# A change to a kernel

A Trainium2 kernel in raw Bass. Each change is traced through the code before it is run; then its result is given, and at the end why.

## The inputs

From the reference program:

~~~python
D_MODEL = 1024
BATCH = 1
SEQ = 512
DEPTH = 2
D_NSA = 512
D_LRU = 512
D_CONV = 512
D_MIX = D_NSA + D_LRU + D_CONV
HEAD_DIM = 64
N_HEADS = D_NSA // HEAD_DIM
N_KV = 2
N_REP = N_HEADS // N_KV
KV_W = N_KV * HEAD_DIM
L_CMP = 32
S_CMP = 16
CMP_HIDDEN = 256
L_SLC = 64
K_SEL = 16
WINDOW = 512
Q_BLOCK = 128
N_BRANCH = 3
ROPE_THETA = 10000.0
LRU_BLOCKS = 8
LRU_BLOCK_W = D_LRU // LRU_BLOCKS
LRU_CONV = 4
LRU_C = 8.0
CONV_K = 31
EPS = 1e-6
NEG = -1e30
FORCE = 1e4
COL_SIZES = (D_NSA, KV_W, KV_W, KV_W, KV_W, KV_W, KV_W, N_HEADS * N_BRANCH,
             D_NSA, D_LRU, D_LRU, D_CONV, D_CONV, D_CONV)
N_IN = D_NSA * 2 + KV_W * 6 + N_HEADS * N_BRANCH + D_LRU * 2 + D_CONV * 3
GRID_W = 64
MEM_LEN = 256
NEG_2 = -1e30
A_HEADS = 8
A_KV_HEADS = 2
B_HEADS = 8
B_KV_HEADS = 2
B_WINDOW = 128
C_HEADS = 8
C_Q_RANK = 256
C_KV_RANK = 128
C_NOPE = 64
C_ROPE = 32
C_V = 64
D_HEADS = 8
D_WIN_R = 8
D_WIN_C = 16
X_HEADS = 4
X_HEAD_DIM = 128
IN_AB = sum(AB_SIZES)
def setup_inputs(seed=0):
    out = dict(first_inputs(seed))
    for name, value in second_inputs(seed + 1).items():
        if name != "x":
            out[name + "_2"] = value
    return out
def setup_inputs(seed=0):
    import zlib
    import numpy as np
    out = dict(_drawn_inputs(seed))
    spreads = {}
    factors = {'norm_g': 3.485,
     'b_gate': 8.0,
     'cmp_pos': 8.0,
     'lru_b_a': 8.0,
     'lru_b_i': 8.0,
     'conv_dw_b': 3.587,
     'conv_ln_g': 6.511,
     'conv_ln_b': 7.163,
     'g_mix_2': 3.475,
     'g_qa_2': 8.0,
     'g_ka_2': 8.0,
     'sink_b_2': 64.0,
     'g_cq_2': 8.0,
     'g_ckv_2': 8.0,
     'rpb_d_2': 6.407,
     'g_xq_2': 7.287,
     'g_mem_2': 4.42}
    for name, (base, spread) in spreads.items():
        noise = np.random.default_rng([zlib.crc32(name.encode()), seed]).standard_normal(out[name].shape)
        drawn = base * np.exp(spread * noise) if base else spread * noise
        out[name] = __import__('jax').numpy.asarray(drawn.astype(out[name].dtype))
    for name, factor in factors.items():
        out[name] = (out[name] * factor).astype(out[name].dtype)
    return out
~~~

## The kernel

This version passes the check below. Parts that the changes do not touch are left out, as marked.

~~~python
from contextlib import ExitStack
import numpy as np
import concourse.bass as bass
from concourse import mybir
F32 = mybir.dt.float32
F32R = mybir.dt.float32r
I32 = mybir.dt.int32
ALU = mybir.AluOpType
ACT = mybir.ActivationFunctionType
AX = mybir.AxisListType
P = 128
T = 512
NT = T // P
D = 1024
DC = D // P
LAYERS = 2
HD = 64
# ... lines 18 to 21 left out
CONV_K = 31
# ... lines 23 to 32 left out
RAW_RING = 7
SPLIT_RING = 4
# ... lines 35 to 49 stand in the diff
HEAD_KINDS = ("q", "z_nsa", "qn", "qr")
class Strip:
    def __init__(self, part, kind, idx, weight, layer, col, chunks, operand, width=P, cols=T, twice=False, stat=None):
        self.part, self.kind, self.idx, self.weight, self.layer = part, kind, idx, weight, layer
        self.col, self.width, self.chunks, self.operand, self.cols = col, width, chunks, operand, cols
# ... lines 55 to 57 left out
        if kind in HEAD_KINDS:
            first = col - P * idx + HD * idx
            self.columns = np.concatenate([np.arange(first, first + HD), np.arange(first + 4 * HD, first + 5 * HD)])
class Piece:
    def __init__(self, at, k, m, w, strip):
        self.at, self.k, self.m, self.w, self.strip = at, k, m, w, strip
        self.whole = strip.whole
        self.pool = not self.whole and not (strip.part[0] in ("XK", "XV") and k)
def plan():
    strips = []
    def add(*a, **k):
# ... lines 69 to 75 stand in the diff
             ("z_nsa", 0), ("z_nsa", 1), ("z_nsa", 2), ("z_nsa", 3)]
        for kind, *i in b:
            if kind == "c":
                add(("B", l), "cmp1", tuple(i), "cmp_w1", (l, i[0]), P * i[1], 16, ("cmp", l, i[0]), cols=2 * N_CMP)
            elif kind == "d":
# ... lines 81 to 86 stand in the diff
            add(("OUT", l), "resid", c, "w_out", l, P * c, 12, ("mix", l), stat=("h1", l + 1) if l + 1 < LAYERS else ("h2", 0))
    for l in range(LAYERS):
# ... lines 89 to 120 left out
        for half in range(2):
# ... lines 122 to 128 left out
    at, pieces = 0, []
    for n, s in enumerate(strips):
        s.n, s.pieces = n, []
# ... lines 132 to 138 left out
def part_range(strips, part):
    ns = [s.n for s in strips if s.part == part]
    return range(ns[0], ns[-1] + 1)
# ... lines 142 to 149 left out
PARAM_AT = {}
# ... lines 151 to 166 left out
def build(nc, stream, x_in, mem_in, pos_in, par_in, const_in, extra_in, lruw_in, bias_in, out, counts):
    STRIPS, PIECES, _ = plan()
    new = {}
    first_pass = counts is None
    with ExitStack() as ctx:
# ... lines 172 to 178 left out
        def mark(topic, key=None, by=1):
            seen = new.setdefault(topic, {})
            seen["#"] = seen.get("#", 0) + by
            assert key is None or key not in seen, (topic, key)
            if key is not None:
                seen[key] = seen["#"]
            return sem(topic), by
        def after(topic, key=None):
            if key is None:
                return sem(topic), new[topic]["#"]
            if first_pass:
                return sem(topic), 1
            return sem(topic), counts[topic][key]
# ... lines 192 to 206 left out
        ybuf = sb("ybuf", [P, 12, T])
# ... lines 208 to 213 left out
        PAD = CONV_K - 1
        CONV_W = 4 * (PAD + T)
# ... lines 216 to 222 stand in the diff
        bank = [ctx.enter_context(nc.psum_tensor(f"bank{i}", [P, T], F32)) for i in range(8)]
        def C(name):
            a, w = CONST_AT[name]
            return consts[:, a:a + w]
        def PR(name, l=0, i=0, w=1):
            a, _ = PARAM_AT[(name, l)]
            return par[:, a + i:a + i + w]
# ... lines 230 to 253 left out
        def tiles(part):
# ... lines 255 to 281 left out
            elif kind in ("A2", "B2", "C2", "D2"):
                half = part[1]
                heads = range(8) if kind in ("A2", "B2") else range(4)
                for j in range(len(heads) // 2):
                    for i in range(NT):
                        for r in range(2):
# ... lines 288 to 312 left out
                            out.append(dict(q=q, k=k, nk=nk, mask=mask, scale=scale, sink=sink, gate=None, pv=pv,
                                            size=2, pos=r, width=HD, y=ybuf[:, yc, qs], chunks=[yc]))
# ... lines 315 to 337 left out
        u_lru, xc, lr, li, la, gb = tmp(0, T + 3), temp[:, T + 8:2 * T + 8], temp[:, 2 * T + 8:3 * T + 8], \
# ... lines 339 to 342 left out
        vraw = [tmp(4), tmp(5)]
        cmpf = temp[:, 6 * T:6 * T + 1024]
        hid = temp[:, 8 * T:8 * T + 124].rearrange("p (c n) -> p c n", c=2)
        vcr = temp[:, 8 * T + 124:8 * T + 186]
        kcr = temp[:, 8 * T + 186:8 * T + 248]
# ... lines 348 to 353 stand in the diff
        upb, actf = tmp(2), tmp(3)
        mstd = tmp(5, MEM)
# ... lines 356 to 371 left out
        UNITS = []
# ... lines 373 to 424 left out
        for i, step in enumerate(PROGRAM):
            if step[0] == "attend":
                FOLLOWS[step[1]] = next(part_range(STRIPS, st[1])[0] for st in PROGRAM[i:] if st[0] == "strips")
        TURNS = [s.n for s in STRIPS if s.kind in ("v_s", "v_w", "v", "vd", "ukv", "xv")]
# ... lines 429 to 451 stand in the diff
                PROGRAM[i] = ("end", ENDS)
                ENDS += 1
        def split_topic(p):
            return "weights_split_pool" if PIECES[p].pool else "weights_split"
        SLOT_OF, BEFORE_IN_SLOT, used = {}, {}, [None] * SPLIT_RING
        for p, q in enumerate(PIECES):
            if not q.whole:
# ... lines 459 to 464 stand in the diff
            return temp[:, (6 * T + MEM * h):(6 * T + MEM * h + MEM)]
        def mixed(name, k):
            return ybuf[:, mixed_chunk(name, k), :]
        def mixed_chunk(name, k):
            if name[0] == "mix":
                return (4, 0, 8)[k // 4] + k % 4
            return (k + 4) % 8 if name == ("mix2", 1) else k
        def extras(part):
            ex = {}
            def at(i, *stage):
                ex.setdefault(i, []).append(stage)
# ... lines 476 to 493 stand in the diff
                for k in range(4):
                    at(4 + k, "split", ("mix2", 0), k)
                for j in range(3):
                    at(8 * (j + 1) + 8, "split", ("mix2", 0), 4 + j)
# ... lines 498 to 542 left out
        def sums(t):
            at = 136 + t["size"] * (t["g"] % (SUMS // t["size"]))
# ... lines 545 to 571 left out
        def _(sp):
            sp.dma_start(par[:, :], par_in).then_inc(*mark("par_in", 0, 16))
            def load(p):
                q = PIECES[p]
                at, m, w = q.at, q.m, q.w
                if p >= RAW_RING:
                    last = p - RAW_RING
# ... lines 579 to 588 left out
            sp.dma_start(ybuf[:, 1, :].bitcast(I32), pos_in.partition_broadcast(P)).then_inc(*mark("pos_in", 0, 16))
            for p in range(STRIPS[2].pieces[0], len(PIECES)):
                load(p)
            for c in range(DC):
                sp.wait_ge(*after("y_out", c))
                sp.dma_start(out[P * c:P * c + P, :], ybuf[:, c, :]).then_inc(*mark("stored", c, 16))
            sp.wait_ge(*after("stored"))
        @block.tensor
        def _(pe):
# ... lines 598 to 601 left out
            def factor_sum(name):
                _, total, nt, at, _, _, _ = sums_of(name)
                if name == ("h1", 0):
                    pe.wait_ge(*after("const_in", 0))
                pe.wait_ge(*after("squares_added", (name, DC - 1)))
# ... lines 607 to 611 left out
            def factor_spread(name):
# ... lines 613 to 617 left out
                if name == ("h2", 0):
                    r = sums_of(("first", 0))[5]
# ... lines 620 to 631 stand in the diff
                    else:
                        pe.wait_ge(*after(split_topic(p), p))
                    for k in range(k0, k0 + m):
                        if k in between:
                            between[k]()
                        if fresh and s.operand[0] == "cmp":
                            pe.wait_ge(*after("cmp_blocks", s.operand[1:]))
                        elif fresh and s.operand[0] == "hid":
                            pe.wait_ge(*after("cmp_silu", (s.operand[1:], k)))
                        elif fresh:
                            pe.wait_ge(*after("operand", (s.operand, k)))
                        cols = slice((k - k0) * w, (k - k0) * w + w)
                        if s.whole:
                            ins = pe.matmul(dst, w_raw[:, p % RAW_RING, cols], whole_operand(s.operand, k), start=(k == 0), stop=(k == s.chunks - 1))
                        else:
                            j = SLOT_OF[p]
                            ins = three(dst, (w_hi[:, j, cols], w_lo[:, j, cols]), operand(s.operand, k), k == 0, k == s.chunks - 1)
                    ins.then_inc(*mark("weights_used", p))
            def side(n):
# ... lines 651 to 655 left out
                if s.n in TURNS:
                    src, _ = turn_src(s)
                    pe.wait_ge(*after("strip_taken", n))
# ... lines 659 to 663 left out
                if s.kind == "cmp2" and s.idx == 1:
                    pe.wait_ge(*after("strip_taken", n))
# ... lines 666 to 722 left out
            def attend(part):
                ts, between = ATT[part], extras(part)
                def scores(pair):
                    for t in pair:
# ... lines 727 to 733 stand in the diff
                            if x == 1:
                                ins.then_inc(*mark("scores", t["a"]))
                def turn(t):
# ... lines 737 to 739 left out
                        pe.wait_ge(*after("probs_copied", a - 2))
                    for b, (_, rows) in enumerate(t["pv"]):
# ... lines 742 to 750 stand in the diff
                                    stop=(branch == branches - 1 and last))
                    if last:
                        ins.then_inc(*mark("values", a))
# ... lines 754 to 761 stand in the diff
                            for t in pair:
                                value(t, b)
# ... lines 764 to 768 left out
                for i in range(len(ts) + OUT_LAG + 1):
                    if i % 2 == 0:
# ... lines 771 to 773 left out
                        if TURN_LAG <= s < len(pairs) + TURN_LAG:
                            for t in pairs[s - TURN_LAG]:
# ... lines 776 to 785 stand in the diff
                    ins.then_inc(*mark(kind, l))
                elif kind in ("ln_spread", "ln_spread_factor"):
                    pe.wait_ge(*after("ln_mean" if kind == "ln_spread" else "ln_factor", l))
                    f = LN_MEAN if kind == "ln_spread" else LN_R
# ... lines 790 to 794 left out
            def pe_end(k):
                pe.drain().then_inc(*mark("part_ended_pe", ("P", k)))
                pe.wait_ge(*after("part_ended_act", ("A", k)))
                pe.wait_ge(*after("part_ended", ("D", k)))
            seen = set()
            for step in PROGRAM:
                kind = step[0]
                if kind == "strips":
                    rng = part_range(STRIPS, step[1])
                    name = FACTOR.get(step[1])
                    for n in rng:
                        between = {}
                        if name is not None and n == rng[0] + 1:
                            between = {0: lambda: factor_sum(name), 3 * STRIPS[n].chunks // 4: lambda: factor_spread(name)}
# ... lines 809 to 820 left out
        def _(act):
            state = {"split": 0}
            def split_to(p_end):
                while state["split"] <= min(p_end, len(PIECES) - 1):
                    p = state["split"]
                    state["split"] += 1
                    if PIECES[p].whole:
                        continue
                    m, w, j = PIECES[p].m, PIECES[p].w, SLOT_OF[p]
                    act.wait_ge(*after(f"weights_in{p % RAW_RING}", p))
                    if BEFORE_IN_SLOT[p] is not None:
                        act.wait_ge(*after("weights_used", BEFORE_IN_SLOT[p]))
                    act.activation(w_hi[:, j, 0:m * w], w_raw[:, p % RAW_RING, 0:m * w], ACT.Copy
                                   ).then_inc(*mark("weights_high", p))
# ... lines 835 to 841 left out
            def norm(name, g, l, last):
                if name in LAST_USE:
                    act.wait_ge(*after("weights_used", last_of(LAST_USE[name])))
                for c in range(DC):
# ... lines 846 to 851 left out
                    else:
                        act.wait_ge(*after("strip_taken", SOURCE[name][c]))
# ... lines 854 to 866 left out
                act.wait_ge(*after("factor_spread", name))
                act.activation(mstd if name[0] == "mem" else rstd[:, :], bank[7][:, 0:P * nt], ACT.Copy).then_inc(*mark("factor_in", name))
# ... lines 869 to 876 stand in the diff
                    act.wait_ge(*after("strip_taken", n))
                    act.activation(gb, gb, ACT.Sigmoid).then_inc(*mark("glu_sig", n))
                elif k == "g":
                    act.wait_ge(*after("strip_taken", n))
                    act.activation(gsb, gsb, ACT.Sigmoid, bias=PR("b_gate", s.layer)[0:24, :]).then_inc(*mark("gates_sig", s.layer))
                elif k in ("qn", "kn", "cq", "ckv"):
                    act.wait_ge(*after("strip_taken", n))
# ... lines 884 to 886 left out
                elif k == "cmp1":
                    kv, c = s.idx
                    act.wait_ge(*after("strip_taken", n))
                    act.activation(hid[:, c, :], hid[:, c, :], ACT.Silu).then_inc(*mark("cmp_silu", (s.layer, c)))
                elif k == "pw2":
                    act.wait_ge(*after("strip_taken", n))
                    high(("mix", s.layer), 8 + s.idx, mixed(("mix", s.layer), 8 + s.idx))
                elif k == "resid" and s.stat is not None:
                    act.wait_ge(*after("strip_taken", n))
                    if s.stat == ("h2", 0):
                        x = x_t[:, s.idx, :]
                        square(("first", 0), s.idx, x)
                        act.wait_ge(*after("squares", (("first", 0), s.idx)))
                        act.activation(x, x, ACT.Copy, scale=PR("final_g", 0, s.idx)).then_inc(*mark("x_gained", s.idx))
# ... lines 901 to 908 left out
                elif k == "cmp2" and s.idx == 0:
                    act.wait_ge(*after("strip_taken", n))
                    act.activation(kc_hi[:, :, 0:N_CMP], kcr.rearrange("p (g n) -> p g n", g=2), ACT.Copy
                                   ).then_inc(*mark("kc_high", s.layer[0]))
                elif k in ("qd", "kd", "xq", "xk"):
                    act.wait_ge(*after("strip_taken", n))
# ... lines 915 to 944 left out
            def roped(n):
                s = STRIPS[n]
                for u in s.units:
                    dst = UNITS[u][1]
                    if isinstance(dst, int):
                        rows = 96 if s.kind == "uq" else P
                        act.wait_ge(*after("roped", u))
                        act.activation(side_hi[0:rows, dst, :], rr[0:rows, :], ACT.Copy).then_inc(*mark("roped_high", u))
# ... lines 953 to 955 left out
            def late(n):
# ... lines 957 to 961 left out
                if s.kind == "u_lru":
                    l, c = s.layer, s.idx
                    act.wait_ge(*after("lru_b2", (l, c)))
                    act.activation(lr, lr, ACT.Sqrt).then_inc(*mark("lru_root", (l, c)))
            def attend(part):
                ts, between = ATT[part], extras(part)
# ... lines 968 to 977 left out
                def copy(t):
                    a = t["a"]
                    act.wait_ge(*after("probs_turned", a))
                    if a >= PT_RING:
                        act.wait_ge(*after("values", a - PT_RING))
# ... lines 983 to 999 stand in the diff
                elif kind == "ln_silu":
                    act.wait_ge(*after("ln_scaled", (l, c)))
                    act.activation(acc[:, c, :], acc[:, c, :], ACT.Silu, scale=PR("ln_g", l, c), bias=PR("ln_b", l, c)
# ... lines 1003 to 1006 left out
            def split(name, k):
                g = Y_GROUP.get((name, mixed_chunk(name, k)))
                if g is not None:
                    act.wait_ge(*after("outputs_taken", g))
                high(name, k, mixed(name, k))
            def load_bias(half):
                act.dma_start(bias_t.rearrange("p h a b -> p (h a b)"), bias_in[half]).then_inc(*mark("bias_in", half, 16))
            def sines():
                act.wait_ge(*after("angles", 0))
                act.activation(sin_t[:, :], ybuf[:, 2, :], ACT.Sin).then_inc(*mark("sines", 0))
                act.activation(cos_t[:, :], ybuf[:, 3, :], ACT.Sin).then_inc(*mark("sines", 1))
            def act_end(k):
                act.drain().then_inc(*mark("part_ended_act", ("A", k)))
# ... lines 1020 to 1080 left out
        def _(dve):
            state = {"split": 0}
            def settle(ins):
                ins.then_inc(*mark("dve_step"))
                dve.wait_ge(*after("dve_step"))
            def split_to(p_end):
                while state["split"] <= min(p_end, len(PIECES) - 1):
                    p = state["split"]
                    state["split"] += 1
                    if PIECES[p].whole or PIECES[p].pool:
                        continue
                    n, j = PIECES[p].m * PIECES[p].w, SLOT_OF[p]
                    dve.wait_ge(*after("weights_high", p))
                    dve.tensor_tensor(w_lo[:, j, 0:n], w_raw[:, p % RAW_RING, 0:n], w_hi[:, j, 0:n].bitcast(F32), ALU.subtract
                                      ).then_inc(*mark("weights_split", p))
# ... lines 1096 to 1121 left out
            def factor(name):
                _, _, nt, at, v, r, t = sums_of(name)
                r1 = sums_of(("first", 0))[5]
                if name == ("h2", 0):
                    factor(("first", 0))
                    dve.wait_ge(*after("factor", ("first", 0)))
# ... lines 1128 to 1132 left out
                else:
                    dve.tensor_scalar(v, bank[7][:, at:at + nt], 1.0 / D, EPS, ALU.mult, ALU.add).then_inc(*mark("mean_square", name))
# ... lines 1135 to 1144 left out
            def scaled(n, dst, rows=P, factor=None):
                s = STRIPS[n]
                f = rstd if factor is None else factor
                return dve.tensor_tensor(dst, bank[n % 2][0:rows, 0:s.cols], f[0:rows, 0:s.cols], ALU.mult)
            def evac(n):
                s = STRIPS[n]
# ... lines 1151 to 1158 stand in the diff
                    scaled(n, u_lru[:, LRU_K - 1:]).then_inc(*mark("strip_taken", n))
                    dve.wait_ge(*after("strip_taken", n))
                    w = lambda j: PR("lru_conv_w", l, 4 * c + j)
                    settle(dve.tensor_scalar(xc, u_lru[:, 0:T], w(0), PR("lru_conv_b", l, c), ALU.mult, ALU.add))
# ... lines 1163 to 1167 left out
                elif k == "glu_b":
                    scaled(n, gb).then_inc(*mark("strip_taken", n))
                elif k == "glu_a":
                    l, c = s.layer, s.idx
                    u = u_conv[:, c, PAD:]
                    scaled(n, u).then_inc(*mark("strip_taken", n))
                    dve.wait_ge(*after("strip_taken", n))
# ... lines 1175 to 1177 left out
                elif k in ("q", "k_s", "k_w", "k_c", "qr", "kr", "krope"):
                    rows = 96 if k == "krope" else P
                    scaled(n, raw[n % 2][0:rows, :], rows).then_inc(*mark("strip_taken", n))
                elif k == "uq":
                    dve.tensor_copy(raw[n % 2][0:96, :], src[0:96, :]).then_inc(*mark("strip_taken", n))
                elif k in ("v_s", "v_w", "v", "vd"):
                    scaled(n, turn_src(s)[0]).then_inc(*mark("strip_taken", n))
                elif k == "v_c":
                    scaled(n, vcb).then_inc(*mark("strip_taken", n))
                elif k == "g":
                    scaled(n, gsb, 24).then_inc(*mark("strip_taken", n))
                elif k in ("qn", "kn", "cq", "ckv"):
                    scaled(n, HN(n)).then_inc(*mark("strip_taken", n))
                elif k == "cmp1":
                    dve.tensor_copy(hid[:, s.idx[1], :], src[:, 0:62]).then_inc(*mark("strip_taken", n))
                elif k == "cmp2":
                    l = s.layer[0]
                    if s.idx == 0:
                        dve.tensor_copy(kcr, src[:, 0:62]).then_inc(*mark("strip_taken", n))
# ... lines 1197 to 1204 left out
                        dve.tensor_copy(vcr, src[:, 0:62]).then_inc(*mark("strip_taken", n))
                elif k == "pw2":
                    c = 8 + s.idx
                    dve.tensor_tensor(ybuf[:, c, :], src[:, :], ybuf[:, c, :], ALU.mult).then_inc(*mark("strip_taken", n))
                elif k == "resid":
                    dve.tensor_tensor(x_t[:, s.idx, :], src[:, :], x_t[:, s.idx, :], ALU.add).then_inc(*mark("strip_taken", n))
# ... lines 1211 to 1220 left out
                    dve.tensor_copy(vraw4[:, i, :], src[:, :]).then_inc(*mark("strip_taken", n))
# ... lines 1222 to 1235 left out
            def head_factor(n):
                w, size, v, r, t = head_sums(n)
# ... lines 1238 to 1305 left out
            def rope(n):
                s = STRIPS[n]
                for u in s.units:
                    dst = UNITS[u][1]
# ... lines 1310 to 1328 left out
            def later(n):
                if STRIPS[n].kind in ("qn", "kn"):
                    rope(n)
                if STRIPS[n].kind == "u_lru":
# ... lines 1333 to 1341 stand in the diff
                    head_norm(n)
                if s.kind == "u_lru":
# ... lines 1344 to 1347 left out
                    dve.scalar_tensor_tensor(out=lr, in0=xc, scalar=1.0, in1=lr, op0=ALU.add, op1=ALU.mult).then_inc(*mark("lru_b2", (l, c)))
            def cmp_blocks(l, kv):
                if kv == 1:
                    dve.wait_ge(*after("weights_used", last_of(cmp_strip(l, 0, 1))))
                pos = PR("cmp_pos", l, 32 * kv, 32).rearrange("p (a k) -> p a k", a=2)
                dst = cmpf[:, 0:992].rearrange("p (k g n) -> p k g n", k=16, g=2)
# ... lines 1354 to 1362 left out
            def attend(part):
                ts, between = ATT[part], extras(part)
# ... lines 1365 to 1392 left out
                        ins = dve.tensor_scalar(e, e, total, None, ALU.mult)
                    ins.then_inc(*mark("probs", a))
# ... lines 1395 to 1401 stand in the diff
                        ins = dve.tensor_copy(t["y"], o if w == HD else o.rearrange("p (r q) -> p r q", r=2))
                    ins.then_inc(*mark("outputs_taken", g))
                for i in range(len(ts) + OUT_LAG + 1):
                    if i == OUT_LAG + 3:
                        split_to(last_of(FOLLOWS[part]))
                    if i < len(ts):
                        maxed(ts[i])
                    if NORM_LAG <= i < len(ts) + NORM_LAG:
# ... lines 1410 to 1424 stand in the diff
                elif kind == "ln_centre":
                    dve.wait_ge(*after("ln_spread", l))
                    dve.tensor_tensor(acc[:, c, :], acc[:, c, :], bank[0][:, :], ALU.subtract).then_inc(*mark("ln_centred", (l, c)))
                elif kind == "ln_factor":
                    dve.wait_ge(*after("ln_var", l))
# ... lines 1430 to 1435 left out
                    dve.tensor_tensor(LN_R, LN_R, LN_T, ALU.mult).then_inc(*mark("ln_factor", l))
                elif kind == "ln_scale":
                    dve.wait_ge(*after("ln_spread_factor", l))
                    dve.tensor_tensor(acc[:, c, :], acc[:, c, :], bank[0][:, :], ALU.mult).then_inc(*mark("ln_scaled", (l, c)))
                elif kind == "ln_split":
                    low(("un", l), c, acc[:, c, :])
            def dve_end(k):
                dve.drain().then_inc(*mark("part_ended", ("D", k)))
# ... lines 1444 to 1469 stand in the diff
                ang, k, r, rc = (ybuf[:, i, :] for i in range(4))
                settle(dve.tensor_copy(ang, k.bitcast(I32)))
# ... lines 1472 to 1483 left out
                half = float(np.float32(np.pi / 2))
# ... lines 1485 to 1554 left out
        def _(pool):
            def settle(ins):
                ins.then_inc(*mark("pool_step"))
                pool.wait_ge(*after("pool_step"))
# ... lines 1559 to 1568 left out
            def layer_norm(l):
                pool.wait_ge(*after("conv_taps", l))
                s = [u_conv[:, c, PAD:] for c in range(4)]
                pool.tensor_tensor(s[0], acc[:, 0, :], acc[:, 1, :], ALU.add).then_inc(*mark("ln_pool"))
                pool.tensor_tensor(s[1], acc[:, 2, :], acc[:, 3, :], ALU.add).then_inc(*mark("ln_pool"))
                pool.wait_ge(*after("ln_pool"))
                pool.tensor_tensor(s[0], s[0], s[1], ALU.add).then_inc(*mark("ln_added", l))
                for c in range(4):
                    pool.wait_ge(*after("ln_centred", (l, c)))
                    pool.tensor_tensor(s[c], acc[:, c, :], acc[:, c, :], ALU.mult).then_inc(*mark("ln_pool"))
                for a, b in ((0, 1), (2, 3), (0, 2)):
# ... lines 1580 to 1586 stand in the diff
                    pool.wait_ge(*after("weights_high", p))
                    pool.tensor_tensor(w_lo[:, j, 0:n], w_raw[:, p % RAW_RING, 0:n], w_hi[:, j, 0:n].bitcast(F32), ALU.subtract
                                       ).then_inc(*mark("weights_split_pool", p))
                if p == last_of(1):
# ... lines 1591 to 1594 left out
def shape_constants():
# ... lines 1596 to 1611 left out
    pos = np.arange(T)
# ... lines 1613 to 1629 left out
def pack_weights(a):
    strips, pieces, size = plan()
# ... lines 1632 to 1636 left out
    for s in strips:
        if isinstance(s.weight, tuple):
            name, half = s.weight
# ... lines 1640 to 1651 left out
def pack_params(a):
# ... lines 1653 to 1655 left out
    def put(name, l, v):
        at, w = PARAM_AT[(name, l)]
        out[:v.shape[0], at:at + w] = v
    for l in range(LAYERS):
# ... lines 1660 to 1664 left out
        pos = a["cmp_pos"][l].reshape(2, 16, 2, HD).transpose(3, 0, 2, 1).reshape(HD, 64)
# ... lines 1666 to 1714 left out
~~~

## The check

Each version is built for the chip and then run in the instruction-level simulator with its race detector on. The run must end, and the outputs must be finite and agree with the reference within bounds. A version can fail by a data race, a semaphore race, a deadlock, NaN or inf, wrong values, a read of memory that it has not written, or a refusal by the build. The simulator fills memory that was never written with NaN and refuses most reads of bytes that still belong to an earlier tile. The race detector takes semaphore waits and drains, with what follows from them, as order. Queue order serves between TensorE's matmuls and transposes, except in the row-tile case below; on another engine it does not order a compute instruction's write after an earlier compute instruction's read, whatever the distance. It also counts as data races, when nothing orders them, two engines on one PSUM bank and 32-partition quadrant, reads included; two matmuls from different row tiles of one tiling mode into one bank and quadrant; and two Pool instructions in which different Q7 cores both read or both write the same 16 partitions, the cores being counted from each operand's start partition. A wait on an engine's compute instruction covers its earlier compute instructions. Most reads of SBUF or PSUM bytes last written under another tensor's name are refused, padding included.

## Change 1, to the kernel above

~~~diff
--- before.py
+++ after.py
@@ -35,15 +35,16 @@
 TURN_LAG = 2
 VALUE_LAG = 3
 OUT_LAG = 7
-LN_TILES = 54
+LN_TILES = 60
 NORM_LAG = 2
 LOW_LAG = 2
 E_RING = 6
 PT_RING = 4
-SCORES = (1, 2, 3)
 SUMS = 24
-TAPS = {"A": [0, 0, 0, 0, 3] + 3 * [6, 1, 6, 1, 3],
-        "B": [5, 0, 5, 1, 5, 1, 1, 0, 4, 1, 5, 1, 5, 1, 5, 2, 5, 5, 6, 6, 6]}
+TAPS = {"A": [0, 0, 1] + 3 * [0, 5, 1],
+        "B": [5, 0, 5, 1, 5, 1, 1, 0, 4, 1, 5, 1, 5, 1, 5, 2, 5, 5, 6, 6, 5],
+        "NSA": [0, 0, 0] + 12 * [1, 1, 1, 0]}
+FILL_STEPS = [3, 5, 6, 8, 9, 11, 12, 14, 15, 17, 18, 20, 21, 23, 24, 26]
 COLS = dict(zip(
     ("q", "k_c", "v_c", "k_s", "v_s", "k_w", "v_w", "g", "z_nsa", "u_lru", "z_lru", "glu_a", "glu_b", "z_conv"),
     np.cumsum([0, 512, 128, 128, 128, 128, 128, 128, 24, 512, 512, 512, 512, 512]).tolist()))
@@ -69,7 +70,7 @@
         strips.append(Strip(*a, **k))
     for l in range(LAYERS):
         for c in range(4):
-            for kind in ("z_lru", "u_lru", "glu_b", "glu_a", "z_conv"):
+            for kind in ("u_lru", "glu_b", "glu_a"):
                 add(("A", l), kind, c, "w_in", l, COLS[kind] + P * c, DC, ("h1", l))
         b = [("k_c", 0), ("v_c", 0), ("q", 0), ("c", 0, 0), ("q", 1), ("c", 0, 1), ("q", 2), ("d", 0), ("q", 3), ("c", 1, 0),
              ("k_s", 0), ("c", 1, 1), ("v_s", 0), ("d", 1), ("k_w", 0), ("g", 0), ("v_w", 0),
@@ -81,6 +82,8 @@
                 add(("B", l), "cmp2", i[0], "cmp_w2", (l, i[0]), 0, 2, ("hid", l, i[0]), width=HD, cols=2 * N_CMP, twice=True)
             else:
                 add(("B", l), kind, i[0], "w_in", l, COLS[kind] + P * i[0], DC, ("h1", l))
+        for kind, c in [(k, c) for half in (0, 2) for k in ("z_lru", "z_conv") for c in (half, half + 1)]:
+            add(("Z", l), kind, c, "w_in", l, COLS[kind] + P * c, DC, ("h1", l))
         for c in range(4):
             add(("PW", l), "pw2", c, "conv_w_pw2", l, P * c, 4, ("un", l))
         for c in range(DC):
@@ -216,7 +219,7 @@
         conv_area = sb("conv_area", [P, CONV_W + 5 * T])
         u_conv = conv_area[:, 0:CONV_W].rearrange("p (c t) -> p c t", c=4)
         acc = conv_area[:, CONV_W:CONV_W + 4 * T].rearrange("p (c t) -> p c t", c=4)
-        TEMP = 11 * T
+        TEMP = 12 * T
         temp = sb("temp", [P, TEMP])
         def tmp(i, n=T):
             return temp[:, i * T:i * T + n]
@@ -348,6 +351,7 @@
         gsb = temp[0:24, 9 * T:10 * T]
         hs, hm, vcb = [tmp(6), tmp(7)], tmp(5), tmp(9)
         krb = tmp(10)
+        zl = [tmp(10), tmp(11)]
         E = [tmp(i) for i in range(E_RING)]
         PT = [tmp(E_RING + i) for i in range(PT_RING)]
         gbuf = [tmp(0), tmp(1)]
@@ -429,23 +433,33 @@
         for i, n in enumerate(TURNS):
             STRIPS[n].turn = i
         ATT, Y_GROUP, at_tile, at_group = {}, {}, 0, 0
-        held = {}
+        held, emptied = {}, {}
         for step in PROGRAM:
             if step[0] == "attend":
                 ts = tiles(step[1])
                 family = {"NSA": ("mix", step[1][1]), "X2": ("mix3", step[1][1]), "A2": ("mix2", 0), "B2": ("mix2", 0)}.get(step[1][0], ("mix2", 1))
                 for t in ts:
                     t["a"], t["g"] = at_tile, at_group
-                    banks = SCORES if step[1][0] == "NSA" and at_tile - ts[0]["a"] < LN_TILES else SCORES + (0,)
+                    t["first"], t["last"] = t["pos"] == 0, t["pos"] == t["size"] - 1
+                    nsa = step[1][0] == "NSA"
+                    banks = (1, 2, 3, 0) if not nsa else (2, 3, 7) if at_tile - ts[0]["a"] < LN_TILES else (2, 3, 7, 1)
+                    t["out"] = 6 if nsa or at_group % 2 == 0 else 7
+                    t["emptied"] = emptied.get(t["out"])
+                    if t["last"]:
+                        emptied[t["out"]] = at_group
                     t["bank"] = banks[(at_tile - ts[0]["a"]) % len(banks)]
                     t["held"] = held.get(t["bank"])
                     held[t["bank"]] = at_tile
-                    t["first"], t["last"] = t["pos"] == 0, t["pos"] == t["size"] - 1
                     at_tile += 1
                     at_group += t["last"]
                     for c in t["chunks"]:
                         Y_GROUP[family, c] = t["g"]
                 ATT[step[1]] = ts
+        FILL, FILL_AT = {}, {}
+        for l in range(LAYERS):
+            FILL["NSA", l] = part_range(STRIPS, ("Z", l))
+            ps = [p for n in FILL["NSA", l] for p in STRIPS[n].pieces]
+            FILL_AT["NSA", l] = {2 * s: p for s, p in zip(FILL_STEPS, ps)}
         ENDS = 0
         for i, step in enumerate(PROGRAM):
             if step[0] == "end":
@@ -459,6 +473,9 @@
                 SLOT_OF[p] = len(SLOT_OF) % SPLIT_RING
                 BEFORE_IN_SLOT[p] = used[SLOT_OF[p]]
                 used[SLOT_OF[p]] = p
+        def fill_done(part, i):
+            p = FILL_AT.get(part, {}).get(i - 2)
+            return None if p is None or PIECES[p].strip.pieces[-1] != p else PIECES[p].strip.n
         def last_of(n):
             return STRIPS[min(n, len(STRIPS) - 1)].pieces[-1]
         def XV(h):
@@ -476,18 +493,20 @@
             kind = part[0]
             if kind == "NSA":
                 l = part[1]
-                at(8, "ln_sum", l)
-                at(10, "ln_mean", l)
-                at(12, "ln_spread", l)
+                at(31, "z_silu", l, 0)
+                at(56, "z_silu", l, 1)
+                at(55, "ln_sum", l)
+                at(57, "ln_mean", l)
+                at(59, "ln_spread", l)
+                at(75, "ln_var", l)
+                at(77, "ln_factor", l)
+                at(80, "ln_spread_factor", l)
                 for c in range(4):
-                    at(14 + c, "ln_centre", l, c)
-                    at(44 + c, "ln_scale", l, c)
+                    at(61 + c, "ln_centre", l, c)
+                    at(82 + c, "ln_scale", l, c)
                     at(96 + c // 2, "ln_silu", l, c)
                     at(98 + c // 2, "ln_split", l, c)
                     at(66 + c, "split", ("mix", l), c)
-                at(35, "ln_var", l)
-                at(37, "ln_factor", l)
-                at(41, "ln_spread_factor", l)
                 for j in range(3):
                     at(24 * (j + 1) + 10, "split", ("mix", l), 4 + j)
             elif kind == "B2":
@@ -620,12 +639,12 @@
                     for i in range(nt):
                         ins = pe.matmul(bank[5][:, P * i:P * i + P], r[:, i:i + 1].to_broadcast([P, P]), ident, start=True, stop=True)
                     ins.then_inc(*mark("first_spread", 0))
-            def strip(n, fresh, between):
+            def strip(n, fresh, between, only=None):
                 s = STRIPS[n]
-                if n >= 2:
+                if n >= 2 and only in (None, s.pieces[0]):
                     pe.wait_ge(*after("strip_taken", n - 2))
                 dst = bank[n % 2][0:s.out, 0:s.cols]
-                for p in s.pieces:
+                for p in s.pieces if only is None else (only,):
                     k0, m, w = PIECES[p].k, PIECES[p].m, PIECES[p].w
                     if s.whole:
                         pe.wait_ge(*after(f"weights_in{p % RAW_RING}", p))
@@ -727,7 +746,7 @@
                         if t["held"] is not None:
                             pe.wait_ge(*after("maxed", t["held"]))
                         if part[0] == "NSA" and t["a"] == ts[LN_TILES]["a"]:
-                            pe.wait_ge(*after("ln_scaled", (part[1], 3)))
+                            pe.wait_ge(*after("strip_taken", FILL[part][-1]))
                     for x, y in ((0, 0), (0, 1), (1, 0)):
                         for t in pair:
                             ins = pe.matmul(score_bank(t), t["q"][x], t["k"][y], start=(x + y == 0), stop=(x == 1))
@@ -742,9 +761,9 @@
                         ins = pe.transpose(bank[4 + a % 2][0:rows, P * b:P * b + P], E[a % E_RING][:, P * b:P * b + rows], ident)
                     ins.then_inc(*mark("probs_turned", a))
                 def value(t, b):
-                    a, g, w, r = t["a"], t["g"], t["width"], t["pos"] % 2
+                    a, w, r = t["a"], t["width"], t["pos"] % 2
                     v, rows = t["pv"][b]
-                    dst = bank[6 + g % 2][HD * r:HD * r + HD, 0:P] if w == HD else bank[6 + g % 2][:, P * r:P * r + P]
+                    dst = bank[t["out"]][HD * r:HD * r + HD, 0:P] if w == HD else bank[t["out"]][:, P * r:P * r + P]
                     branches, branch = t["size"] // 2, t["pos"] // 2
                     last = b == len(t["pv"]) - 1
                     ins = pe.matmul(dst, v, PT[a % PT_RING][0:rows, P * b:P * b + P], start=(branch == 0 and b == 0),
@@ -754,8 +773,8 @@
                 def values(pair):
                     for t in pair:
                         pe.wait_ge(*after("probs_copied", t["a"]))
-                        if t["first"] and t["g"] >= 2:
-                            pe.wait_ge(*after("outputs_taken", t["g"] - 2))
+                        if t["first"] and t["emptied"] is not None:
+                            pe.wait_ge(*after("outputs_taken", t["emptied"]))
                     blocks = range(len(pair[0]["pv"]))
                     if pair[0]["width"] == HD:
                         for b in blocks:
@@ -776,10 +795,15 @@
                                 turn(t)
                         if VALUE_LAG <= s < len(pairs) + VALUE_LAG:
                             values(pairs[s - VALUE_LAG])
+                    if i in FILL_AT.get(part, ()):
+                        p = FILL_AT[part][i]
+                        strip(PIECES[p].strip.n, False, {}, p)
                     for stage in between.get(i, ()):
                         extra_stage(*stage)
             def extra_stage(kind, l, c=None):
                 if kind in ("ln_sum", "ln_var"):
+                    if kind == "ln_sum":
+                        pe.wait_ge(*after("strip_taken", FILL["NSA", l][-1]))
                     pe.wait_ge(*after("ln_added" if kind == "ln_sum" else "ln_squares", l))
                     for i in range(NT):
                         ins = pe.matmul(bank[0][:, i:i + 1], u_conv[:, 0, PAD + P * i:PAD + P * i + P], C("ones")[:, 0:1], start=True, stop=True)
@@ -869,8 +893,12 @@
             def evac(n):
                 s = STRIPS[n]
                 k = s.kind
-                if k in ("z_lru", "z_conv", "z_nsa"):
-                    c = s.idx + {"z_nsa": 0, "z_lru": 4, "z_conv": 8}[k]
+                if k == "z_lru":
+                    z = zl[s.idx % 2]
+                    act.wait_ge(*after("strip_taken", n))
+                    act.activation(z, z, ACT.Silu).then_inc(*mark("z_silu", n))
+                elif k in ("z_conv", "z_nsa"):
+                    c = s.idx + {"z_nsa": 0, "z_conv": 8}[k]
                     act.wait_ge(*after("strip_taken", n))
                     act.activation(ybuf[:, c, :], ybuf[:, c, :], ACT.Silu).then_inc(*mark("z_silu", n))
                 elif k == "glu_b":
@@ -983,17 +1011,28 @@
                     rows, n = t["pv"][0][1], P * len(t["pv"])
                     act.activation(PT[a % PT_RING][0:rows, 0:n], bank[4 + a % 2][0:rows, 0:n], ACT.Copy).then_inc(*mark("probs_copied", a))
                 for i in range(len(ts) + OUT_LAG + 1):
-                    if i == OUT_LAG + 3:
+                    if i == (max(FILL_AT[part]) + 4 if part in FILL_AT else OUT_LAG + 3):
                         split_to(last_of(FOLLOWS[part]))
+                    if part in FILL_AT and i == 0:
+                        split_to(STRIPS[FILL[part][0]].pieces[-1])
                     if 2 * TURN_LAG <= i < len(ts) + 2 * TURN_LAG:
                         copy(ts[i - 2 * TURN_LAG])
                     if i < len(ts):
                         exps(ts[i])
+                    if i in FILL_AT.get(part, ()):
+                        split_to(min(FILL_AT[part][i] + 2, last_of(FILL[part][-1])))
                     for stage in between.get(i, ()):
                         extra_stage(*stage)
             def extra_stage(kind, l, c=None):
                 if kind == "split":
+                    if l[0] == "mix" and c == 0:
+                        act.wait_ge(*after("weights_used", last_of(FILL["NSA", l[1]][-1])))
+                    if l[0] == "mix" and c < 4:
+                        act.wait_ge(*after("z_mixed", (l[1], c)))
                     split(l, c)
+                elif kind == "z_silu":
+                    for n in FILL["NSA", l][4 * c:4 * c + 4]:
+                        evac(n)
                 elif kind == "ln_factor":
                     act.wait_ge(*after("ln_mean_square", l))
                     act.activation(LN_R, LN_V, ACT.Sqrt).then_inc(*mark("ln_root", l))
@@ -1151,8 +1190,10 @@
                 k = s.kind
                 dve.wait_ge(*after("weights_used", last_of(n)))
                 src = bank[n % 2]
-                if k in ("z_lru", "z_conv", "z_nsa"):
-                    c = s.idx + {"z_nsa": 0, "z_lru": 4, "z_conv": 8}[k]
+                if k == "z_lru":
+                    scaled(n, zl[s.idx % 2]).then_inc(*mark("strip_taken", n))
+                elif k in ("z_conv", "z_nsa"):
+                    c = s.idx + {"z_nsa": 0, "z_conv": 8}[k]
                     scaled(n, ybuf[:, c, :]).then_inc(*mark("strip_taken", n))
                 elif k == "u_lru":
                     l, c = s.layer, s.idx
@@ -1333,9 +1374,7 @@
                     l, c = STRIPS[n].layer, STRIPS[n].idx
                     dve.wait_ge(*after("lru_root", (l, c)))
                     settle(dve.tensor_tensor(lr, lr, li, ALU.mult))
-                    settle(dve.tensor_tensor_scan(xc, la, lr, 0.0, ALU.mult, ALU.add))
-                    dve.wait_ge(*after("z_silu", n - 1))
-                    settle(dve.tensor_tensor(ybuf[:, 4 + c, :], xc, ybuf[:, 4 + c, :], ALU.mult))
+                    settle(dve.tensor_tensor_scan(ybuf[:, 4 + c, :], la, lr, 0.0, ALU.mult, ALU.add))
             def late(n):
                 s = STRIPS[n]
                 if ends_norm(s):
@@ -1395,7 +1434,7 @@
                 def output(t):
                     g, w = t["g"], t["width"]
                     dve.wait_ge(*after("values", t["a"]))
-                    o = bank[6 + g % 2][:, 0:P if w == HD else 2 * P]
+                    o = bank[t["out"]][:, 0:P if w == HD else 2 * P]
                     if t["gate"] is not None:
                         ins = dve.tensor_tensor(t["y"], o, t["y"], ALU.mult)
                     else:
@@ -1410,15 +1449,24 @@
                         normed(ts[i - NORM_LAG])
                     if OUT_LAG <= i < len(ts) + OUT_LAG and ts[i - OUT_LAG]["last"]:
                         output(ts[i - OUT_LAG])
+                    if fill_done(part, i) is not None:
+                        evac(fill_done(part, i))
                     for stage in between.get(i - LOW_LAG, ()):
-                        if stage[0] in ("split", "ln_split"):
+                        if stage[0] in ("split", "ln_split", "z_silu"):
                             extra_stage(*stage)
                     for stage in between.get(i, ()):
-                        if stage[0] not in ("split", "ln_split"):
+                        if stage[0] not in ("split", "ln_split", "z_silu"):
                             extra_stage(*stage)
+                    taps(part, i)
             def extra_stage(kind, l, c=None):
                 if kind == "split":
                     low(l, c, mixed(l, c))
+                elif kind == "z_silu":
+                    for n in FILL["NSA", l][4 * c:4 * c + 2]:
+                        y = ybuf[:, 4 + STRIPS[n].idx, :]
+                        dve.wait_ge(*after("z_silu", n))
+                        dve.tensor_tensor(y, y, zl[STRIPS[n].idx % 2], ALU.mult).then_inc(*mark("z_mixed", (l, STRIPS[n].idx)))
+                        dve.wait_ge(*after("z_mixed", (l, STRIPS[n].idx)))
                 elif kind == "ln_mean":
                     dve.wait_ge(*after("ln_sum", l))
                     dve.tensor_scalar(LN_MEAN, bank[0][:, 0:NT], 1.0 / 512, None, ALU.mult).then_inc(*mark("ln_mean", l))
@@ -1444,26 +1492,28 @@
                 dve.wait_ge(*after("part_ended_pe", ("P", k)))
                 dve.wait_ge(*after("part_ended_act", ("A", k)))
             def taps(part, i):
-                if part[0] in TAPS:
-                    before = 0 if part[0] == "A" else sum(TAPS["A"])
-                    a = before + sum(TAPS[part[0]][:i])
-                    b = a + TAPS[part[0]][i]
-                else:
+                if part[0] not in TAPS or i >= len(TAPS[part[0]]):
                     return
                 l = part[1]
-                for t in range(a, b):
+                kinds = list(TAPS)
+                a = sum(sum(TAPS[k]) for k in kinds[:kinds.index(part[0])]) + sum(TAPS[part[0]][:i])
+                banked = sum(TAPS["A"]) + sum(TAPS["B"]) - 1
+                def home(t):
+                    c, j = t // CONV_K, t % CONV_K
+                    return bank[2][:, :] if t < banked and j < CONV_K - 1 else acc[:, c, :]
+                for t in range(a, a + TAPS[part[0]][i]):
                     c, j = t // CONV_K, t % CONV_K
                     w = PR("dw_w", l, CONV_K * c + j)
-                    run = bank[2][:, :]
+                    if j == 0:
+                        ins = dve.tensor_scalar(home(t), u_conv[:, c, 0:T], w, PR("dw_b", l, c), ALU.mult, ALU.add)
+                    else:
+                        ins = dve.scalar_tensor_tensor(out=home(t), in0=u_conv[:, c, j:j + T], scalar=w, in1=home(t - 1),
+                                                       op0=ALU.mult, op1=ALU.add)
                     if t == 4 * CONV_K - 1:
-                        dve.scalar_tensor_tensor(out=acc[:, c, :], in0=u_conv[:, c, j:j + T], scalar=w, in1=run,
-                                                 op0=ALU.mult, op1=ALU.add).then_inc(*mark("conv_taps", l))
+                        ins.then_inc(*mark("conv_taps", l))
                         dve.wait_ge(*after("conv_taps", l))
-                    elif j == 0:
-                        settle(dve.tensor_scalar(run, u_conv[:, c, 0:T], w, PR("dw_b", l, c), ALU.mult, ALU.add))
                     else:
-                        settle(dve.scalar_tensor_tensor(out=acc[:, c, :] if j == CONV_K - 1 else run, in0=u_conv[:, c, j:j + T], scalar=w,
-                                                        in1=run, op0=ALU.mult, op1=ALU.add))
+                        settle(ins)
             def tables():
                 dve.wait_ge(*after("const_in", 0))
                 dve.wait_ge(*after("pos_in", 0))
@@ -1580,7 +1630,7 @@
                     pool.wait_ge(*after("ln_pool"))
                     ins = pool.tensor_tensor(s[a], s[a], s[b], ALU.add)
                     ins.then_inc(*(mark("ln_pool") if a + b != 2 else mark("ln_squares", l)))
-            ends = {part_range(STRIPS, ("B", l))[-1]: l for l in range(LAYERS)}
+            ends = {part_range(STRIPS, ("Z", l))[-1]: l for l in range(LAYERS)}
             for p, q in enumerate(PIECES):
                 if q.pool:
                     n, j = q.m * q.w, SLOT_OF[p]
~~~

### Trace

1. Hunks in order.
 - Constants: `LN_TILES` 54→60; `TAPS` gains "NSA"; `FILL_STEPS` is new; `SCORES` goes.
 - `plan`: `z_lru`/`z_conv` leave part A and become part ("Z", l), eight strips placed after B.
 - `TEMP` 11T→12T; `zl` is `tmp(10)`, `tmp(11)`.
 - Tile banks: NSA scores on 2, 3, 7, then also 1; NSA output on bank 6; `emptied` replaces g-2.
 - `FILL`, `FILL_AT`, `fill_done`: Z pieces run inside NSA attention on banks 0 and 1.
 - `extras`: LN stages move later; `z_silu` stages at 31 and 56.
 - PE `strip(only)`, score guard, `values` guard, `ln_sum` guard.
 - ACT: `z_lru` silu on `zl`, fill splits, two new waits in "split".
 - DVE: `evac` of `z_lru`, the scan into `ybuf`, `z_mixed`, taps with `home(t)`.
 - Pool: `ends` keyed on Z.

2. Do the tap counts still cover 4 × 31 = 124? A is 1 + 3·6 = 19 over 12 entries, matching 4 × 3 strips. B sums to 69 over 21 entries, matching 17 + 4 strips. NSA is 36. The total is 124, so t = 123 marks `conv_taps` at NSA step 49.

3. `banked = 19 + 69 - 1 = 87`. Tap 86 (c=2, j=24) is in bank 2. Tap 87 is the last in B; it reads `home(86)` in bank 2 and writes `acc[:, 2, :]`. Tap 88 stays in acc; tap 93 (c=3, j=0) starts `acc[:, 3, :]`. For c=0, j=30 goes to acc from bank 2. Each tap is settled, so in-place updates are ordered. Bank 2 is left inside B, as before. The ordering of NSA's first score against B's last tap depends on omitted lines; both versions score into bank 2 in the first pair.

4. Does tap 0 at A index 2 see `u_conv` chunk 0? `glu_a` 0 is index 2 itself; formerly the first tap came one strip later. The calling order of `evac` and `taps` is omitted. If taps follow `evac` in the trip, the data is there. Nothing printed shows the opposite.

5. Fill schedule. The 16 entries suit two pieces per Z strip. Keys are 6, 10, 12, 16, 18, 22, 24, 28, 30, 34, 36, 40, 42, 46, 48, 52. Strips end at 10, 16, …, 52. `fill_done(part, i)` looks at i-2, so DVE evacuates at 12, 18, 24, 30, 36, 42, 48, 54.

6. Could the weight path deadlock? ACT at i=0 splits pieces 0 and 1; at piece k's step it splits up to k+2. Piece k+2 needs `weights_used` of piece k-2 in the four-slot ring, issued by PE at an earlier step. For k=13 (i=46), piece 15 needs piece 11, used at PE step 40. Pool needs only `weights_high`. PE piece 15 at step 52 is ready. This closes.

7. Banks 0 and 1. `strip` waits `strip_taken` n-2 on the first piece only, and later pieces continue the same group with `k == 0` as start. Attention uses 2, 3, 7, 4, 5 and 6 meanwhile. Tile 60 waits `strip_taken` of the last Z strip (DVE step 54) before bank 1 enters at tile 63. `ln_sum` at 55 makes the same wait before bank 0. DVE step 54 needs scores 54, issued by PE at 54, so there is no cycle.

8. Score pairs: banks (2,3), (7,2), (3,7) repeat, then (2,3), (7,1). No pair shares a bank, so the two row tiles of one pair never meet in one. Each reuse waits `maxed` of the holder, for example tile 60 on tile 57.

9. Single output bank 6. If a group has six tiles (0–5), the next group's tile 6 has values at PE step 12 and waits output 5, issued at DVE step 12. DVE first needs `maxed(12)`, whose scores PE issues earlier in step 12, and `values` of tile 5 from PE step 10. The wait is satisfiable.

10. `zl` lifetime. `z_lru` 0 and 1 are written at DVE 12 and 18, silued on ACT at 31 after `strip_taken`, and multiplied on DVE at 33 with a `z_mixed` wait. `z_lru` 2 rewrites `zl[0]` at DVE 36, after that wait. The second half runs at 42, ACT 56, DVE 58. E and PT fill `tmp(0)` to `tmp(9)`, so no overlap. The scan output in `ybuf[:, 4 + c, :]` is written in A and settled before the multiply.

11. The removed wait on `z_silu` n-1 guarded the old gate; the product now waits on its own `z_silu`. `z_conv` silu at ACT 31 and 56 precedes later `exps`, which DVE waits on before `pw2`, so that read is covered.

12. LN chain. Pool runs `layer_norm` after the last Z split and `conv_taps` (DVE 49). `ln_sum` PE 55, `ln_mean` DVE 57, `ln_spread` PE 59, centre DVE 61–64, `ln_var` PE 75 after Pool, `ln_factor` 77 on ACT and DVE, spread PE 80, scale 82–85, `ln_silu` from 96. Every wait points to an earlier step or an earlier place in the step. ACT's `split_to` of the following strip is at 56, after all fill pieces are used.

13. Bank 7 as a score bank: earlier readers in layer 0 are `factor` on DVE and the factor copies on ACT, and the copies feed `rstd`, which the strips' evacuations need. Tile 2 has no holder in layer 0; the side work's banks are omitted. The old code wrote bank 7 from group 1 in the same attention without a guard in its first groups.

14. Is `h1` still intact during the fill? Z reads all eight `h1` chunks until PE 52. ACT writes mix operands: k = 0–3 at 66–69, guarded by the `weights_used` wait at c == 0. But `at(24 * (j + 1) + 10, "split", ("mix", l), 4 + j)` writes k = 4 at 34, before fills at 36–52, and carries no wait. If mix chunk 4 shares a slot with `h1`, this is a data race. The mapping in `operand` and `high` is left out. k = 5 at 58 is safe: ACT has by then waited on PE turns issued after step 52.

15. Step 12 stands for semaphores too: `strip_taken` is raised by DVE only, `weights_used` by PE, `z_mixed` by DVE, with unique keys. SBUF growth is 2 KiB per partition and the total cannot be formed. The operands are legal: DVE reads PSUM as a single tensor input, and Pool touches only SBUF.

16. Weighing. The printed fill, bank, LN and `zl` orders all close. The riskiest access is the ACT write of mix chunk 4 at step 34 beside fill reads of `h1`; its closing line is not printed. The guard at c == 0 shows that the sharing was placed at k = 0, which favours separate storage for k = 4–6 without proving it. The tap at A index 2 ranks second. The forecast is a pass, with a data race as the main alternative.

Verdict before the run: it passes the check (chance of passing: 60 in 100).

### Result

The version passed the check. It also gave the right result on a Trainium2 chip.

## Why change 1 passed

A near version failed with a data race:

~~~text
PsumBankConflict: PSUM bank conflict (core 0): PE WRITE(bank0) and the earlier DVE READ(bank0) both use PSUM bank 0, partitions 0-31, and nothing orders them: the earlier instruction is DVE instruction #529 and engine PE is only synchronized with DVE instructions through #528.
Prior Instruction I-21039 : DVE TensorTensor wait:S[s_weights_used]>=88 out=[dt.float32@ybuf_set+5632:[[6144, 128], [1, 512]]] in=[dt.float32@bank0_set:[[512, 128], [1, 512]], dt.float32@rstd_set:[[512, 128], [1, 512]]] op=AluOpType.mult  update:S[s_strip_taken]++1
[cut]
~~~

From that version to this one:

~~~diff
--- before.py
+++ after.py
@@ -803,4 +803,6 @@
             def extra_stage(kind, l, c=None):
                 if kind in ("ln_sum", "ln_var"):
+                    if kind == "ln_sum":
+                        pe.wait_ge(*after("strip_taken", FILL["NSA", l][-1]))
                     pe.wait_ge(*after("ln_added" if kind == "ln_sum" else "ln_squares", l))
                     for i in range(NT):
~~~

The easiest break is bank 0 changing hands inside NSA attention. The last Z strip is evacuated at DVE step 54, and at PE step 55 `ln_sum` overwrites bank 0 with `start=True` matmuls.

The wait on `ln_added` does not cover that evacuation. Pool's `layer_norm` follows `conv_taps`, raised at DVE step 49, five steps earlier. The tile-60 guard on `strip_taken` comes after step 55.

The line that keeps it right is `pe.wait_ge(*after("strip_taken", FILL["NSA", l][-1]))` under `ln_sum`, the only difference from the near version. Its message shows a PE write of bank0 against a DVE read writing `ybuf_set+5632`. 5632 / 512 = 11, the chunk of `z_conv` 3, the last Z strip. Its update is `s_strip_taken`, exactly the semaphore the line waits on. The message as shown does not print the PE instruction, but `ln_sum` is PE's first write of bank 0 after that strip, and the repair adds its wait there alone. PE was ordered only through #528, likely the instruction of `output` whose `outputs_taken` PE meets at step 54, one instruction short of #529.

The rule is in the message and the check: two engines on one bank and quadrant need order, reads included. The Trainium skill's PSUM page says the hardware does not arbitrate such collisions.

The trace in hindsight. The forecast was right. Step 7 decided it, naming the `ln_sum` wait before bank 0; steps 5 and 12 gave its times, 54 and 55. Step 16 nevertheless ranked the mix chunk 4 write as riskiest, ahead of this bank.

Step 14's "carries no wait" is false as to the code: `split` has `act.wait_ge(*after("outputs_taken", g))` when a group is recorded. That wait need not cover the fill's `h1` reads, so the doubt was about storage that is not printed. Step 4 (order of `evac` and `taps`), step 13 (side work's banks) and step 14 (`operand` and `high`) rested on left-out lines. The simulator pass reports no such race on this build, without showing which hidden lines close them.

To carry over. When matmul strips are moved into an attention loop and their PSUM bank is reused by a later stage, check that the stage waits for the last strip's evacuation or for a later compute instruction of DVE, not only for a chain that branches off DVE earlier.
